# A change to a kernel

A Trainium2 kernel in raw Bass. Each change is traced through the code before it is run; then its result is given, and at the end why.

## The inputs

From the reference program:

~~~python
D_MODEL = 1024
BATCH = 1
SEQ = 128
DEPTH = 2
DEC_BATCH = 1
DEC_SEQ = 256
PAST_LEN = 128
GRID_W = 64
N_MIXERS = 2
N_LAYERS_A = (DEPTH + 1) // 2
N_LAYERS_B = DEPTH // 2
HD_A = 64
H_A = D_MODEL // (2 * HD_A)
H_B = 16
HD_B = D_MODEL // H_B
NA_KH = 8
NA_KW = 16
ROPE_BASE = 10000.0
N_GROUPS = 4
EXP_PER_GROUP = 8
N_EXPERTS = N_GROUPS * EXP_PER_GROUP
TOP_K = 2
D_EXPERT = 512
MOE_BLOCK = 128
Q_BLOCK = 128
LN_EPS = 1e-5
DEEPNORM_ALPHA = (2.0 * DEPTH) ** 0.25
DEEPNORM_BETA = (8.0 * DEPTH) ** -0.25
kernel_name = 'hybrid_diffattn_natten_hmoe_prefix_step'
_drawn_inputs = setup_inputs
def setup_inputs(seed: int = 0) -> dict:
    key = jax.random.key(seed)
    ks = jax.random.split(key, 26)
    f32 = jnp.float32
    D = D_MODEL
    def nrm(k, shape, scale):
        return jax.random.normal(k, shape, f32) * scale
    return {
        'x_prompt': nrm(ks[0], (BATCH, SEQ, D), 1.0),
        'x_sample': nrm(ks[1], (DEC_BATCH, DEC_SEQ, D), 1.0),
        'cache_a_k': nrm(ks[2], (DEC_BATCH, N_LAYERS_A, PAST_LEN, 2 * H_A, HD_A), 1.0),
        'cache_a_v': nrm(ks[3], (DEC_BATCH, N_LAYERS_A, PAST_LEN, H_A, 2 * HD_A), 1.0),
        'cache_b_k': nrm(ks[4], (DEC_BATCH, N_LAYERS_B, PAST_LEN, H_B, HD_B), 1.0),
        'cache_b_v': nrm(ks[5], (DEC_BATCH, N_LAYERS_B, PAST_LEN, H_B, HD_B), 1.0),
        'c': nrm(ks[6], (DEC_BATCH, D), 1.0),
        'c_ctx': nrm(ks[7], (D,), 1.0),
        'w_ada': nrm(ks[8], (DEPTH, D, 6 * D), 0.5 * D ** -0.5),
        'b_ada': nrm(ks[9], (DEPTH, 6 * D), 0.02),
        'ln_g': 1.0 + nrm(ks[10], (DEPTH, 2, D), 0.02),
        'ln_b': nrm(ks[11], (DEPTH, 2, D), 0.02),
        'w_qkv_a': nrm(ks[12], (N_LAYERS_A, D, 3 * D), D ** -0.5),
        'lam_a': nrm(ks[13], (N_LAYERS_A, 4, HD_A), 0.1),
        'subln_a': 1.0 + nrm(ks[14], (N_LAYERS_A, 2 * HD_A), 0.02),
        'w_o_a': nrm(ks[15], (N_LAYERS_A, D, D), DEEPNORM_BETA * D ** -0.5),
        'w_qkv_b': nrm(ks[16], (N_LAYERS_B, D, 3 * D), D ** -0.5),
        'rpb_b': nrm(ks[17], (N_LAYERS_B, H_B, 2 * NA_KH - 1, 2 * NA_KW - 1), 0.02),
        'w_o_b': nrm(ks[18], (N_LAYERS_B, D, D), DEEPNORM_BETA * D ** -0.5),
        'w_rg': nrm(ks[19], (DEPTH, D, N_GROUPS), D ** -0.5),
        'b_rg': nrm(ks[20], (DEPTH, N_GROUPS), 0.01),
        'w_re': nrm(ks[21], (DEPTH, D, N_EXPERTS), D ** -0.5),
        'b_re': nrm(ks[22], (DEPTH, N_EXPERTS), 0.01),
        'w_gate': nrm(ks[23], (DEPTH, N_EXPERTS, D, D_EXPERT), D ** -0.5),
        'w_up': nrm(ks[24], (DEPTH, N_EXPERTS, D, D_EXPERT), D ** -0.5),
        'w_down': nrm(ks[25], (DEPTH, N_EXPERTS, D_EXPERT, D), DEEPNORM_BETA * D_EXPERT ** -0.5),
    }
def setup_inputs(seed=0):
    import zlib
    import numpy as np
    out = dict(_drawn_inputs(seed))
    spreads = {}
    factors = {'cache_b_k': 6.238,
     'cache_b_v': 5.197,
     'lam_a': 8.0,
     'subln_a': 31.501,
     'rpb_b': 200.0,
     'b_rg': 54.463,
     'b_re': 64.0}
    for name, (base, spread) in spreads.items():
        noise = np.random.default_rng([zlib.crc32(name.encode()), seed]).standard_normal(out[name].shape)
        drawn = base * np.exp(spread * noise) if base else spread * noise
        out[name] = jnp.asarray(drawn.astype(out[name].dtype))
    for name, factor in factors.items():
        out[name] = (out[name] * factor).astype(out[name].dtype)
    return out
~~~

## The kernel

This version passes the check below. Parts that the changes do not touch are left out, as marked.

~~~python
from contextlib import ExitStack
import math
import numpy as np
import concourse.bass as bass
from concourse import mybir
P = 128
D = 1024
KD = D // P
NT = 3
LAYERS = 2
HEADS = 16
HD = 64
PAIRS = HEADS // 2
NE = 32
# ... lines 15 to 17 left out
TOPK = 2
G = 4
BLK = P // G
FW = DE // G
W = 2 * FW
WD = D // G
NB = (NT * P * TOPK + NE * (BLK - 1)) // BLK
NBX = NB + 2
RING = 6
HALVES = 2
GU, DN = 4, 2
POOL_CHUNKS = (3, 5)
CH = 2048
GRID_W = 64
NA_KH, NA_KW = 8, 16
ROWS = 256 // GRID_W
BM = 6
SCALE = HD ** -0.5
ALPHA = (2.0 * LAYERS) ** 0.25
EPS = 1e-5
# ... lines 38 to 47 left out
C_ID, C_POS, C_FLIP, C_TRI, C_ONE, C_IOTA, C_TOK, C_ROPE, C_WIN, C_THR, C_SPARE, C_PIECE, C_SEL, C_ZERO = np.cumsum(
# ... lines 49 to 52 left out
T_NACT = T_CUM + N_CUM
T_NBLK, T_LAST, T_ODD, T_EVEN, T_N = (T_NACT + i for i in range(1, 6))
# ... lines 55 to 81 left out
def backbone_kernel(nc, x_prompt, x_sample, cache_a_k, cache_a_v, cache_b_k, cache_b_v, c, c_ctx,
# ... lines 83 to 86 left out
    with ctx:
        def sb(name, shape, dt=F32):
            return ctx.enter_context(nc.sbuf_tensor(name, shape, dt))
# ... lines 90 to 92 left out
        def sem(name):
            return ctx.enter_context(nc.semaphore(name))
        def sem2(name):
            return [sem(f"{name}_{l}") for l in range(LAYERS)]
        cst = sb("cst", [P, C_ZERO])
        x = sb("x", [P, NT, D])
        modb = sb("modb", [P, 4, D])
        wr = sb("wr", [P, LAYERS, KD, NG + NE])
        br = sb("br", [P, LAYERS, NG + NE])
# ... lines 102 to 107 stand in the diff
        negm = sb("negm", [P, 2, 2])
        sums = sb("sums", [P, 2, 2])
        rsum = sb("rsum", [P, 2 * HEADS])
        st = sb("st", [P, 2, 6])
        mv = sb("mv", [P, NT, 2])
        var = sb("var", [P, 8])
        newt = sb("newt", [P, 8])
        rstd = sb("rstd", [P, 8])
        gatew = sb("gatew", [P, 2, NT])
        sloti = sb("sloti", [P, 2 * NT], I32)
        rowi = sb("rowi", [P, NBX], I32)
        idy = sb("idy", [P, 1], I32)
# ... lines 120 to 125 left out
        qkv, hT, qT, kT, kctx, vctx, o = overlay([
# ... lines 127 to 129 left out
        rope, t1 = overlay([("rope", [P, 4, 512], F32), ("t1", [P, D], F32)])
        (btab,) = overlay([("btab", [P, HEADS * BM * GRID_W], F32)])
        yo, xs, xg, sg, hp, hm, _, mst, mbias = overlay([
# ... lines 133 to 141 left out
        lnb = kT[:, :, :].rearrange("p k n -> p (k n)").rearrange("p (v d) -> p v d", v=4)
        rt = kT[:, :, :].rearrange("p k n -> p (k n)")
        ypair = qkv[:, :, :].rearrange("p t n -> p (t n)").rearrange("p (s d) -> p s d", d=D)
        hank = o[:, :, :].rearrange("p t n -> p (t n)")
        ps_t = ctx.enter_context(nc.psum_tensor("ps", [P, 8 * 512], F32))
        ps = ps_t[:, :].rearrange("p (b n) -> p b n", b=8)
        def tile_ps(t):
            return ps_t[:, 1024 * t:1024 * (t + 1)]
        ident = cst[:, C_ID:C_ID + P]
        ones = cst[:, C_ONE:C_ONE + P]
        tri = cst[:, C_TRI:C_TRI + P]
        mdram = nc.dram_tensor("mdram", (LAYERS, 2, 6 * D), F32).ap()
        xmod = nc.dram_tensor("xmod", (NT * P, D), F32).ap()
# ... lines 155 to 161 stand in the diff
        mt_ps, mt_rdy, hp_act, hp_dve = sem("mt_ps"), sem("mt_rdy"), sem("hp_act"), sem("hp_dve")
        mbias_ld = sem("mbias_ld")
        mblk_saved = [sem(f"mblk_saved{i}") for i in range(2)]
        mblk_ev = sem("mblk_ev")
        mod_ld, mod_used, lnb_ld = sem("mod_ld"), sem("mod_used"), sem("lnb_ld")
        lam_rdy = sem("lam_rdy")
        pad_zero, pad_done = sem("pad_zero"), sem("pad_done")
        hank_ld, flip_done, flip_used = sem("hank_ld"), sem("flip_done"), sem("flip_used")
        out_done = sem("out_done")
        ctx_ld = sem2("ctx_ld")
        h_rdy, hT_ps, hT_rdy = sem2("h_rdy"), sem2("hT_ps"), sem2("hT_rdy")
        qkv_done, qkv_ev = sem2("qkv_done"), sem2("qkv_ev")
        wo_done = sem2("wo_done")
        roped = sem("roped")
        qk_ps, qT_ev, kT_ev = sem2("qk_ps"), sem2("qT_ev"), sem2("kT_ev")
        sc_done, negm_rdy, exp_done, comb_done = sem2("sc_done"), sem2("negm_rdy"), sem2("exp_done"), sem2("comb_done")
        pT_done, pT_ev, pv_done, o_ev, o_rdy = sem2("pT_done"), sem2("pT_ev"), sem2("pv_done"), sem2("o_ev"), sem2("o_rdy")
        oT_ps, oT_rdy = sem2("oT_ps"), sem2("oT_rdy")
        xm_rdy, xmod_w, xT_ps, xT_rdy = sem2("xm_rdy"), sem2("xmod_w"), sem2("xT_ps"), sem2("xT_rdy")
        rt_pe, rt_dve, rt_act = sem2("rt_pe"), sem2("rt_dve"), sem2("rt_act")
        tab_rdy, tok_rdy = sem2("tab_rdy"), sem2("tok_rdy")
        moe_land = [[sem(f"moe_land{l}_{i}") for i in range(RING)] for l in range(LAYERS)]
        gu_used, dn_used = sem2("gu_used"), sem2("dn_used")
# ... lines 185 to 192 stand in the diff
        QKV_B = ADA1 + 3 * KD
        WO0.append(QKV_B + 12)
        MOE0 = [QKV_B, WO0[1] + WO_N]
# ... lines 196 to 208 left out
        ADA_BANK = (6, 6, 7, 7, 0, 6)
        def wait_chunk(eng, n):
            eng.wait_ge(st_land[n % RING], 16 * (n // RING + 1))
        def table(eng, col, lo, hi):
            return eng.value_load(tabi[0:1, bass.ds(col, 1)] if not isinstance(col, int) else tabi[0:1, col:col + 1],
                                  min_val=lo, max_val=hi)
        def wait_apart(eng, step, s, value):
            eng.wait_ge(s, value)
            eng.sem_inc(step, 1)
# ... lines 218 to 223 left out
        def _(sp):
            def load_ada(i, k):
                n = ada_chunk(i, k)
                lo = (i % 3) * CH
                sp.wait_ge(st_free, n + 1)
# ... lines 229 to 235 left out
            for l in range(LAYERS):
                wq = w_qkv[l].rearrange("a (k p) n -> p (a k) n", k=KD)
                for cidx in range(12):
                    n = qkv_chunk(l, cidx)
                    g, ck = cidx // 4, cidx % 4
                    sp.wait_ge(st_free, n + 1)
                    if l and cidx < RING:
                        sp.wait_ge(*taken(0, n % RING, freed))
                    sp.dma_start(raw[:, n % RING, :].rearrange("p (k n) -> p k n", k=2),
                                 wq[:, 2 * ck:2 * ck + 2, g * D:(g + 1) * D]).then_inc(st_land[n % RING], 16)
# ... lines 246 to 249 left out
                for c in range(WO_N):
                    n = WO0[l] + c
                    sp.wait_ge(st_free, n + 1)
                    sp.dma_start(raw[:, n % RING, :].rearrange("p (k n) -> p k n", k=2),
                                 wo[:, 2 * c:2 * c + 2, :]).then_inc(st_land[n % RING], 16)
                if l == 0:
                    for i in range(3, 6):
                        for k in range(KD):
                            load_ada(i, k)
# ... lines 259 to 264 stand in the diff
                def load(i):
                    at = odd + i
                    e = table(sp, T_LIST + at, 0, NE - 1)
                    base = (at % HALVES) * RING
                    freed = table(sp, T_CUM + 2 - HALVES + at, 0, NB)
                    for s in range(RING):
                        if isinstance(i, int):
                            sp.wait_ge(st_free, MOE0[l] + RING)
                        else:
                            sp.wait_ge(*taken(l, s, freed))
                            sp.wait_ge(moe_land[l][s], i * 16 + 16)
                        dst = ring[:, bass.ds(base + s, 1), :]
                        if s < GU:
                            src = (w_gate, w_up)[s % 2][l, bass.ds(e, 1)]
                            src = src.rearrange("a (p k) n -> p (a k) n", k=KD)[:, 4 * (s // 2):4 * (s // 2) + 4, :]
                            dst = dst.rearrange("p a (k n) -> p (a k) n", k=4)
                        else:
                            src = w_down[l, bass.ds(e, 1)]
                            src = src.rearrange("a (c m p) n -> p (a c) m n", c=2, m=2)[:, s - GU, :, :]
                            dst = dst.rearrange("p a (m n) -> p (a m) n", m=2)
                        sp.dma_start(dst, src).then_inc(moe_land[l][s], 16)
                load(0)
# ... lines 287 to 292 stand in the diff
                pool.dma_start(bpad[hf], consts[0:HEADS * BM, C_ZERO:C_ZERO + P]).then_inc(pad_zero, 16)
            pool.wait_ge(pad_zero, 32)
            for hf in range(2):
                pool.dma_start(bpad[hf].rearrange("(h m) n -> h m n", m=BM)[:, :, 48:48 + 2 * NA_KW - 1],
                               rpb_b[0, :, 5 - hf:5 - hf + BM, :]).then_inc(pad_done, 16)
            def rows(l, cnd, vec):
                return mdram[l, cnd:cnd + 1, vec * D:(vec + 1) * D].to_broadcast([P, D])
            def load_mod(l, stage):
                for cnd in range(2):
                    for i, vec in enumerate((3 * stage + 1, 3 * stage)):
                        pool.dma_start(modb[:, 2 * cnd + i, :], rows(l, cnd, vec)).then_inc(mod_ld, 16)
            def load_ln(l, stage):
                for cnd in range(2):
                    pool.dma_start(lnb[:, cnd, :], rows(l, cnd, 3 * stage + 2)).then_inc(lnb_ld, 16)
                for i, w in enumerate((ln_g, ln_b)):
                    pool.dma_start(lnb[:, 2 + i, :], w[l, stage:stage + 1, :].to_broadcast([P, D])).then_inc(lnb_ld, 16)
            for l in range(LAYERS):
# ... lines 310 to 312 left out
                if l == 1:
                    for r in range(2):
                        if r:
                            pool.wait_ge(flip_done, 6)
                        for hf in range(2):
                            src = bass.AP(tensor=bpad.tensor, offset=(hf * HEADS * BM + r * 8 * BM) * P,
                                          ap=[[1, 64], [P, 8 * BM], [1, GRID_W]])
                            if r == 0 and hf == 0:
                                pool.wait_ge(pad_done, 32)
                                pool.wait_ge(x_rdy[0], NT)
                            pool.dma_start(hank[64 * hf:64 * hf + 64, :].rearrange("p (a n) -> p a n", n=GRID_W),
                                           src).then_inc(hank_ld, 16)
                nk, nv = ((new_a_k, new_a_v), (new_b_k, new_b_v))[l]
                pool.wait_ge(qkv_ev[l], 6)
                pool.dma_start(nk[0, 0].rearrange("t h d -> t (h d)"), qkv[:, 0, D:2 * D]).then_inc(out_done, 16)
                pool.wait_ge(qkv_ev[l], 9)
                pool.dma_start(nv[0, 0].rearrange("t h d -> t (h d)"), qkv[:, 0, 2 * D:3 * D]).then_inc(out_done, 16)
                if l == 0:
# ... lines 331 to 337 stand in the diff
                pool.wait_ge(pv_done[l], UNITS)
                load_ln(l, 0)
                for t in range(NT):
                    pool.wait_ge(xm_rdy[l], t + 1)
                    pool.dma_start(xmod[t * P:(t + 1) * P, :], qkv[:, t, 0:D]).then_inc(xmod_w[l], 16)
                pool.wait_ge(tok_rdy[l], 1)
                pool.wait_ge(tab_rdy[l], 1)
                n_blk = table(pool, T_NBLK, 24, NB)
                pool.wait_ge(xmod_w[l], 16 * NT)
                pool.wait_ge(out_done, 32 * (l + 1))
                def gather(b):
# ... lines 349 to 351 left out
                    wait_apart(pool, pool_steps, idx_rdy[l], b + 1)
# ... lines 353 to 355 left out
                def store(b):
                    wait_apart(pool, pool_steps, yo_rdy[l], b + 2)
                    pool.tensor_copy(idy[:, :], rowi[:, bass.ds(b, 1)] if not isinstance(b, int) else rowi[:, b:b + 1])\
                        .then_inc(idy_rdy[l], 1)
                    wait_apart(pool, pool_steps, idy_rdy[l], b + 1)
                    pool.indirect_dma_start(out=ybuf.rearrange("r (j w) -> (r j) w", j=G),
                                            out_offset=bass.IndirectOffsetOnAxis(ap=idy[:, 0:1], axis=0),
                                            in_=yo[:, :], in_offset=None).then_inc(y_wr[l], 16)
                def next_gather(b):
                    pool.wait_ge(xs_rdy[l], b + 1)
# ... lines 366 to 391 stand in the diff
            small = 0
            def load(dst, src):
                nonlocal small
                act.dma_start(dst, src).then_inc(ld_small, 16)
# ... lines 396 to 399 left out
            act.dma_start(x[:, 0, :], x_prompt[0]).then_inc(ld_x, 16)
            act.dma_start(x[:, 1:3, :], x_sample[0].rearrange("(t p) d -> p t d", p=P)).then_inc(ld_x, 16)
            act.wait_ge(ld_small, small)
            act.wait_ge(cond_zero, 1)
            act.activation(cond[:, :, 0:2].rearrange("p k c -> p c k"), condr[:, :, :], ACT.Silu).then_inc(cond_rdy, 1)
            load(lamb[:, :], lam_a.rearrange("a f d -> a (f d)").to_broadcast([P, 4 * HD]))
# ... lines 406 to 414 stand in the diff
                    act.wait_ge(mblk_ev, i + 1)
                    lo = (i % 3) * CH
# ... lines 417 to 422 stand in the diff
                act.activation(hT[:, k, P:3 * P].rearrange("p (t n) -> p t n", t=2),
                               ps_t[:, 1024:3072].rearrange("p (t k n) -> p k t n", t=2, k=KD)[:, k],
                               ACT.Identity, bias=modT[:, 0, 1, k:k + 1], scale=modT[:, 1, 1, k:k + 1]).then_inc(hp_act, 1)
            def load_wr(dst, src):
                act.dma_start(dst, src).then_inc(ld_wr, 16)
            for l in range(LAYERS):
                for w, lo, hi in ((w_rg, 0, NG), (w_re, NG, NG + NE)):
                    rows = w[l].rearrange("(j r h b) n -> b r j h n", j=G, h=2, b=G)
                    for b in range(G):
                        for j in range(G):
                            load_wr(wr[b * BLK:(b + 1) * BLK, l, 2 * j:2 * j + 2, lo:hi], rows[b, :, j])
# ... lines 434 to 437 left out
            def take_transposed(dst, done, ready, tiles=range(NT)):
                for t in tiles:
                    act.wait_ge(done, t + 1)
                    act.activation(dst[:, :, t * P:(t + 1) * P], tile_ps(t).rearrange("p (k n) -> p k n", k=KD),
# ... lines 442 to 448 stand in the diff
                            act.wait_ge(qkv_done[l], 2 * g + t + 1)
                        else:
                            act.wait_ge(st_free, RING + qkv_chunk(l, 4 * g + 3) + 1)
                        act.activation(qkv[:, t, g * D:(g + 1) * D], tile_ps(t), ACT.Copy).then_inc(qkv_ev[l], 1)
                    if l == 0 and g < 2:
                        take_ada(1 + g)
                for j in range(PAIRS):
                    act.wait_ge(qk_ps[l], 2 * j + 1)
                    act.activation(qT[:, j, :], ps[:, 4 + 2 * (j % 2), 0:NT * P], ACT.Copy, scale=SCALE).then_inc(qT_ev[l], 1)
                def exps(u):
# ... lines 459 to 464 left out
                    for h in range(2):
                        ins = act.activation(e[:, h, 0:n], ps[:, 2 * (u % 2) + h, 0:n], ACT.Exp,
                                             bias=negm[:, u % 2, h:h + 1], accum_out=sums[:, u % 2, h:h + 1])
                    ins.then_inc(exp_done[l], 1)
                def take_pT(u):
# ... lines 470 to 473 left out
                    if l == 0:
                        act.activation(probT[u % 2][:, 0, 0:n], ps[:, 4 + u % 2, 0:n], ACT.Copy).then_inc(pT_ev[l], 1)
                    else:
                        act.activation(probT[u % 2][:, :, 0:n], ps[:, 4:6, 0:n], ACT.Copy).then_inc(pT_ev[l], 1)
# ... lines 478 to 494 left out
                n_blk = table(act, T_NBLK, 24, NB)
                def body(b):
# ... lines 497 to 499 left out
                    act.activation(hm[:, :, :], ps[:, 3, 0:P].rearrange("p (j n) -> p j n", j=G), ACT.Copy)\
                        .then_inc(hm_rdy[l], 1)
                if l == 0:
                    take_ada(5)
# ... lines 504 to 509 stand in the diff
            pe.sem_inc(st_free, RING)
            for l in range(LAYERS):
                pe.sem_inc(gu_used[l], 2)
                pe.sem_inc(dn_used[l], 2)
                for s in range(RING):
                    pe.sem_inc(moe_land[l][s], 16)
            pe.wait_ge(cond_rdy, 1)
            def ada_wave(i, k):
                if k == 0:
                    pe.wait_ge(mbias_ld, 16 * (i + 1))
                    for j in range(G):
                        mm(ps[j * BLK:(j + 1) * BLK, ADA_BANK[i], :], cst[0:G, C_SEL + j * BLK:C_SEL + (j + 1) * BLK],
# ... lines 522 to 524 left out
                for j in range(G):
                    ins = mm(ps[j * BLK:(j + 1) * BLK, ADA_BANK[i], :], cond[:, k, :],
                             raw[:, n % RING, j * 512:(j + 1) * 512], start=False, stop=(k == KD - 1))
                ins.then_inc(st_free, 1)
            def by_stride(a, k):
                return a.rearrange("p (c k) -> p k c", k=KD)[:, k, :]
            def by_run(a, k):
                return a[:, k * P:(k + 1) * P]
            def transpose_tiles(src, ready, done, rows=by_stride, tiles=range(NT)):
                for t in tiles:
                    pe.wait_ge(ready, t + 1)
                    for k in range(KD):
                        ins = nc.tensor.transpose(tile_ps(t)[:, k * P:(k + 1) * P], rows(src(t), k), ident)
                    ins.then_inc(done, 1)
            def project(lhs, nk, k0, slot, last, tile_done):
                for kk in range(nk):
                    k = k0 + kk
                    for t in range(NT):
                        for hf in range(2):
                            ins = mm(ps[:, 2 * t + hf, :], lhs[:, k, t * P:(t + 1) * P],
                                     raw[:, slot, kk * D + hf * 512:kk * D + (hf + 1) * 512],
                                     start=(k == 0), stop=(k == KD - 1))
                        if tile_done is not None and last and kk == nk - 1 and t < NT - 1:
                            ins.then_inc(tile_done, 1)
                ins.then_inc(st_free, 1)
            pe.wait_ge(ld_x, 32)
            for t in range(NT):
                for k in range(KD):
# ... lines 553 to 570 stand in the diff
                    for ck in range(4):
                        n = qkv_chunk(l, 4 * g + ck)
                        wait_chunk(pe, n)
                        project(hT, 2, 2 * ck, n % RING, ck == 3, qkv_done[l])
                        if l == 0 and g < 2:
                            for kk in (2 * ck, 2 * ck + 1):
                                ada_wave(1 + g, kk)
# ... lines 578 to 585 left out
                if l == 0:
                    pe.wait_ge(roped, 4)
                    pe.wait_ge(mblk_ev, 3)
# ... lines 589 to 592 left out
                for j in range(PAIRS):
# ... lines 594 to 597 left out
                    for t in range(NT):
                        ins = nc.tensor.transpose(ps[:, bq, t * P:(t + 1) * P], qkv[:, t, j * P:(j + 1) * P], ident)
                    ins.then_inc(qk_ps[l], 1)
                    kin = [qkv[:, 0, D + j * P:D + (j + 1) * P], kctx[:, j * P:(j + 1) * P],
                           qkv[:, 1, D + j * P:D + (j + 1) * P], qkv[:, 2, D + j * P:D + (j + 1) * P]]
                    for i in range(4):
                        ins = nc.tensor.transpose(ps[:, bk, i * P:(i + 1) * P], kin[i], ident)
                    ins.then_inc(qk_ps[l], 1)
# ... lines 606 to 612 left out
                def scores(u):
# ... lines 614 to 617 left out
                    for h in range(2):
                        ins = mm(ps[:, 2 * (u % 2) + h, 0:keys[t]],
                                 qT[HD * h:HD * (h + 1), j, t * P:(t + 1) * P],
                                 kT[HD * h:HD * (h + 1), j, key0[t]:key0[t] + keys[t]], start=True, stop=not biased)
                    if biased:
                        m0 = (2 - 2 * (t - 1)) * GRID_W
                        for h in range(2):
                            at = (2 * j + h) * BM * GRID_W + m0
                            ins = mm(ps[:, 2 * (u % 2) + h, P:keys[t]], ident, btab[:, at:at + ROWS * GRID_W],
                                     start=False, stop=True)
                    ins.then_inc(sc_done[l], 1)
                def transpose_prob(u):
# ... lines 630 to 633 left out
                    for h in range(maps):
                        for i in range(nk):
                            ins = nc.tensor.transpose(ps[:, 4 + (u % 2 if l == 0 else h), i * P:(i + 1) * P],
                                                      prob[u % 2][:, h, i * P:(i + 1) * P], ident)
                    ins.then_inc(pT_done[l], 1)
                def attend(u):
# ... lines 640 to 645 left out
                    for h in range(maps):
                        lo = j * P + h * w
                        for i in range(nk):
                            ins = mm(tile_ps(3)[:, lo:lo + w], probT[u % 2][:, h, i * P:(i + 1) * P], values(t, i, lo, lo + w),
# ... lines 650 to 662 left out
                def wo_tile(t):
                    for c in range(WO_N):
# ... lines 665 to 667 left out
                        for kk in range(2):
                            k = 2 * c + kk
                            for hf in range(2):
                                ins = mm(ps[:, 2 * t + hf, :], oT[:, k, t * P:(t + 1) * P],
# ... lines 672 to 680 left out
                def logits(t):
                    pe.wait_ge(xT_rdy[l], t + 1)
                    for k in range(KD):
                        ins = mm(ps[:, 6, t * w36:(t + 1) * w36], hT[:, k, t * P:(t + 1) * P], wr[:, l, k, :],
# ... lines 685 to 690 left out
                if l == 0:
                    pe.wait_ge(ld_wr, 16 * LAYERS * (2 * G * G + 2))
# ... lines 693 to 709 left out
                for t in range(NT):
                    ins = mm(ps[0:NE, 5, 0:1], a_all[:, t, :], ones[:, 0:1], start=(t == 0), stop=(t == NT - 1))
                ins.then_inc(rt_pe[l], 1)
# ... lines 713 to 720 left out
                mm(ps[0:1, 2, T_NBLK:T_NBLK + 1], rt[0:NE, 600:601], ones[0:NE, 0:1], start=True, stop=True)\
                    .then_inc(rt_pe[l], 1)
                pe.wait_ge(rt_dve[l], 5)
                for i in range(2 * NT):
                    ins = mm(ps[:, 1, 0:NBX], rt[:, 2400 + i * P:2400 + (i + 1) * P],
# ... lines 726 to 731 stand in the diff
                pe.wait_ge(tok_rdy[l], 1)
                n_act = table(pe, T_NACT, 2, NE)
                even = table(pe, T_EVEN, 0, 1)
                def gate_up(b, slot, landed):
                    pe.wait_ge(xs_rdy[l], b + 1)
                    for half in range(2):
# ... lines 738 to 740 left out
                        for kk in range(4):
                            k = 4 * half + kk
                            for j in range(G):
                                at = kk * DE + j * FW
                                ins = mm(ps[j * BLK:(j + 1) * BLK, 1, 0:W].rearrange("p (a n) -> p a n", a=2), xs[:, k, :],
                                         w[:, :, at:at + FW], start=(k == 0), stop=(k == KD - 1))
                        ins.then_inc(gu_used[l], 1)
                def transpose_h(b):
                    pe.wait_ge(hp_rdy[l], b + 1)
                    nc.tensor.transpose(ps[:, 3, 0:P], hp[:, :], ident).then_inc(ht_done[l], 1)
                def down(b, slot, landed):
                    pe.wait_ge(hm_rdy[l], b + 1)
                    pe.wait_ge(yo_rdy[l], b + 1)
                    for c in range(2):
                        pe.wait_ge(moe_land[l][GU + c], landed)
                        for q in range(2):
                            for j in range(G):
                                ins = mm(ps[j * BLK:(j + 1) * BLK, 5, 0:WD], hm[:, 2 * c + q, :],
                                         ring[:, slot + GU + c, q * D + j * WD:q * D + (j + 1) * WD],
                                         start=(c + q == 0), stop=(c + q == 2))
                        ins.then_inc(dn_used[l], 1)
                with pe.Fori(0, n_act // HALVES) as pair:
                    for half in range(HALVES):
                        at = pair * HALVES + half
                        landed = (at + even) * 16 + 16
                        first = table(pe, T_CUM + 1 + at, 0, NB)
                        end = table(pe, T_CUM + 2 + at, 1, NB)
# ... lines 768 to 772 left out
        def _(dve):
            v = nc.vector
            def chain(ins):
                dve.drain()
                return ins
# ... lines 778 to 792 stand in the diff
            v.tensor_reduce(lam[:, 0:2], lv[:, :, 0, :], AX, ALU.add).then_inc(lam_rdy, 1)
            chain(v.tensor_scalar(subg[:, :], subg[:, :], 1.0 - LAM_INIT, None, ALU.mult))
            dve.wait_ge(lam_rdy, 2)
            chain(v.tensor_tensor(lam[:, 0:1], lam[:, 2:3], lam[:, 3:4], ALU.subtract))
# ... lines 797 to 805 left out
            def rsqrt(r, a, tmp):
                guess(r, a)
                for _ in range(3):
# ... lines 809 to 815 stand in the diff
                    chain(v.scalar_tensor_tensor(modb[:, sc, :], modb[:, sc, :], 1.0, lnb[:, 2, :], ALU.add, ALU.mult))
            def layer_norm_rows(l):
                dve.wait_ge(lnb_ld, 64 * (2 * l + 1))
                for t in range(NT):
                    sc = 0 if t == 0 else 2
# ... lines 821 to 824 left out
                    chain(v.tensor_tensor(t1[:, :], tile_ps(t), lnb[:, 0 if t == 0 else 1, :], ALU.mult))
                    chain(v.scalar_tensor_tensor(x[:, t, :], x[:, t, :], ALPHA, t1[:, :], ALU.mult, ALU.add))
                    for i in range(2):
                        v.bn_stats(st[:, i, :], x[:, t, i * 512:(i + 1) * 512])
                    dve.drain()
                    chain(v.bn_aggr(mv[:, t, :], st[:, :, :].rearrange("p a b -> p (a b)")))
                    chain(v.tensor_scalar(var[:, 0:1], mv[:, t, 1:2], EPS, None, ALU.add))
                    rsqrt(rstd[:, 0:1], var[:, 0:1], newt[:, 0:1])
                    chain(v.tensor_scalar(x[:, t, :], x[:, t, :], mv[:, t, 0:1], rstd[:, 0:1], ALU.subtract, ALU.mult))
                    chain(v.tensor_tensor(t1[:, :], x[:, t, :], modb[:, sc, :], ALU.mult))
                    v.tensor_tensor(qkv[:, t, 0:D].rearrange("p (j b r) -> p j r b", j=G, b=KD),
                                    t1[:, :].rearrange("p (j r b) -> p j r b", j=G, b=KD),
                                    modb[:, sc + 1, :].rearrange("p (j r b) -> p j r b", j=G, b=KD),
                                    ALU.add).then_inc(xm_rdy[l], 1)
                    dve.drain()
                    scale_rows(t)
                dve.sem_inc(mod_used, 1)
# ... lines 842 to 870 stand in the diff
                        dve.wait_ge(qkv_ev[l], 3 * (g + 1))
                        for t in range(1, NT):
                            hv = qkv[:, t, g * D:(g + 1) * D].rearrange("p (h a b j) -> p h a b j", a=2, b=2, j=16)\
# ... lines 874 to 887 left out
                            dve.drain()
                else:
                    dve.wait_ge(mblk_saved[0], 64)
                    dve.wait_ge(mblk_saved[1], 96)
# ... lines 892 to 900 left out
                def maxima(u):
                    t, j = u // PAIRS, u % PAIRS
                    n = keys[t]
                    sc = ps[:, 2 * (u % 2):2 * (u % 2) + 2, :]
                    dve.wait_ge(sc_done[l], u + 1)
                    v.tensor_reduce(negm[:, u % 2, :], sc[:, :, 0:n], AX, ALU.max, negate=True).then_inc(negm_rdy[l], 1)
# ... lines 907 to 1056 left out
                dve.drain()
# ... lines 1058 to 1061 left out
                dve.drain()
                dve.sem_inc(rt_dve[l], 1)
# ... lines 1064 to 1066 left out
                v.tensor_scalar(tabi[:, T_LAST:T_ODD], ps[0:1, 2, T_NBLK:T_LAST], odd[0:1], -1.0, ALU.add, ALU.add)
                v.tensor_copy(tabi[:, T_ODD:T_EVEN], odd[0:1])
                chain(v.tensor_scalar(tabi[:, T_EVEN:T_N], odd[0:1], -1.0, 1.0, ALU.mult, ALU.add))
                dve.sem_inc(tab_rdy[l], 1)
# ... lines 1071 to 1075 left out
                chain(v.tensor_tensor(half, half, val, ALU.add))
                chain(v.tensor_scalar(rowi[:, :], half, float(G), cst[:, C_PIECE:C_PIECE + 1], ALU.mult, ALU.add))
                chain(v.tensor_scalar(half, val, float(NT * P), float(NT * P), ALU.is_ge, ALU.mult))
# ... lines 1079 to 1090 stand in the diff
                    later = not isinstance(b, int)
                    dve.wait_ge(gath[l], b * 16 + 16)
                    if not (not later and b == 0):
# ... lines 1094 to 1098 left out
                def take_y(b):
                    dve.wait_ge(dn_used[l], b * 2 + 4)
                    if not (isinstance(b, int) and b == 0):
                        dve.wait_ge(y_wr[l], b * 16)
# ... lines 1103 to 1105 left out
                    take_x(b + 1)
                    take_y(b)
                take_x(0)
# ... lines 1109 to 1122 stand in the diff
_OUTS = [(1, 128, 1024), (1, 256, 1024), (1, 1, 128, 16, 64), (1, 1, 128, 8, 128), (1, 1, 128, 16, 64),
         (1, 1, 128, 16, 64)]
def kernel(**inputs):
# ... lines 1126 to 1143 left out
~~~

## The check

Each version is built for the chip and then run in the instruction-level simulator with its race detector on. The run must end, and the outputs must be finite and agree with the reference within bounds. A version can fail by a data race, a semaphore race, a deadlock, NaN or inf, wrong values, a read of memory that it has not written, or a refusal by the build. The simulator fills memory that was never written with NaN and refuses most reads of bytes that still belong to an earlier tile.

## Change 1, to the kernel above

~~~diff
--- before.py
+++ after.py
@@ -102,6 +102,8 @@
         condr = sb("condr", [P, 2, KD])
         cond = sb("cond", [P, KD, BLK])
         modT = sb("modT", [P, 2, 2, KD])
+        lnc = sb("lnc", [P, 2, KD])
+        nmr = sb("nmr", [P, NT])
         lamb = sb("lamb", [P, 4 * HD])
         lam = sb("lam", [P, 4])
         subg = sb("subg", [P, P])
@@ -155,7 +157,7 @@
         ybuf = nc.dram_tensor("ybuf", (TOPK * NT * P + BLK, D), F32).ap()
         bpad = nc.dram_tensor("bpad", (2, HEADS * BM, P), F32).ap()
         ld_small = sem("ld_small")
-        ld_x, ld_wr, cond_zero = sem("ld_x"), sem("ld_wr"), sem("cond_zero")
+        ld_x, ld_wr, cond_zero, lnc_ld = sem("ld_x"), sem("ld_wr"), sem("cond_zero"), sem("lnc_ld")
         st_land = [sem(f"st_land{i}") for i in range(RING)]
         st_free = sem("st_free")
         cond_rdy = sem("cond_rdy")
@@ -185,8 +187,9 @@
         idx_rdy, idy_rdy, gath = sem2("idx_rdy"), sem2("idy_rdy"), sem2("gath")
         xs_rdy, hp_rdy, ht_done, sg_rdy, hm_rdy = sem2("xs_rdy"), sem2("hp_rdy"), sem2("ht_done"), sem2("sg_rdy"), sem2("hm_rdy")
         yo_rdy, y_wr = sem2("yo_rdy"), sem2("y_wr")
-        pool_steps, pe_steps = sem("pool_steps"), sem("pe_steps")
-        yg_ld, x_rdy = sem2("yg_ld"), sem2("x_rdy")
+        pool_steps, sp_steps = sem("pool_steps"), sem("sp_steps")
+        yg_ld = [[sem(f"yg_ld{l}_{t}") for t in range(NT)] for l in range(LAYERS)]
+        x_rdy, y_half, nmr_rdy, rt_free = sem2("x_rdy"), sem2("y_half"), sem("nmr_rdy"), sem2("rt_free")
         QKV_A = KD
         WO0 = [QKV_A + 12 + 2 * KD]
         ADA1 = WO0[0] + WO_N
@@ -259,6 +262,7 @@
                 sp.wait_ge(tab_rdy[l], 1)
                 n_act = table(sp, T_NACT, 2, NE)
                 odd = table(sp, T_ODD, 0, 1)
+                n_blk = table(sp, T_NBLK, 24, NB)
                 if HALVES == 2:
                     sp.wait_ge(xmod_w[l], 16 * NT)
                     sp.wait_ge(out_done, 32 * (l + 1))
@@ -287,6 +291,15 @@
                 with sp.Fori(1, n_act - odd) as i:
                     load(i)
                 freed = table(sp, T_CUM + n_act, 0, NB)
+                wait_apart(sp, sp_steps, y_wr[l], n_blk * 16)
+                for t in range(NT):
+                    sp.dma_start(ypair[:, 2 * t:2 * t + 2, :],
+                                 ybuf[0:2 * NT * P, :].rearrange("(s t p) d -> p t s d", s=TOPK, p=P)[:, t])\
+                        .then_inc(yg_ld[l][t], 16)
+            for t in range(NT):
+                sp.wait_ge(x_rdy[1], t + 1)
+                dst = y_prompt[0] if t == 0 else y_sample[0, (t - 1) * P:t * P, :]
+                sp.dma_start(dst, x[:, t, :]).then_inc(out_done, 16)
         @block.gpsimd
         def _(pool):
             for hf in range(2):
@@ -331,7 +344,7 @@
                     pool.wait_ge(mblk_saved[0], 32)
                     pool.wait_ge(mblk_saved[1], 32)
                 else:
-                    pool.wait_ge(mod_used, 2)
+                    pool.wait_ge(mod_used, 1)
                     pool.wait_ge(mblk_saved[0], 64)
                     pool.wait_ge(mblk_saved[1], 96)
                 load_mod(l, 1)
@@ -366,26 +379,17 @@
                     gather(b + 1)
                 gather(0)
                 next_gather(0)
-                if l == 0:
-                    pool.wait_ge(mod_used, 1)
-                    pool.wait_ge(mblk_saved[1], 64)
-                    load_mod(1, 0)
                 next_gather(1)
                 store(0)
                 with pool.Fori(1, n_blk) as b:
                     next_gather(b + 1)
                     store(b)
+                pool.wait_ge(rt_free[l], 1)
+                load_ln(l, 1)
                 wait_apart(pool, pool_steps, gath[l], n_blk * 16 + 32)
                 wait_apart(pool, pool_steps, y_wr[l], n_blk * 16)
-                load_ln(l, 1)
-                pool.dma_start(ypair[:, 0:2 * NT, :], ybuf[0:2 * NT * P, :].rearrange("(s p) d -> p s d", p=P))\
-                    .then_inc(yg_ld[l], 16)
                 if l == 0:
                     pool.wait_ge(x_rdy[0], NT)
-            for t in range(NT):
-                pool.wait_ge(x_rdy[1], t + 1)
-                dst = y_prompt[0] if t == 0 else y_sample[0, (t - 1) * P:t * P, :]
-                pool.dma_start(dst, x[:, t, :]).then_inc(out_done, 16)
             pool.wait_ge(out_done, 16 * (4 + NT))
         @block.scalar
         def _(act):
@@ -406,9 +410,9 @@
             load(subg[:, :], subln_a.to_broadcast([P, P]))
             def take_ada(i):
                 act.wait_ge(st_free, RING + ada_chunk(i, KD - 1) + 1)
-                if i == 2:
-                    act.wait_ge(mt_ps, 1)
-                elif i > 2:
+                if i == 2 or i == 5:
+                    act.wait_ge(mt_ps, 1 + i // 5)
+                if i > 2:
                     act.wait_ge(mblk_saved[i % 2], 32 * ((i - 1) // 2))
                 act.activation(mst[:, i % 2, :], ps[:, ADA_BANK[i], :], ACT.Copy).then_inc(mblk_ev, 1)
                 if i:
@@ -417,6 +421,12 @@
                     for c in range(2):
                         act.dma_start(mdram[i // 3, c, lo:lo + CH].rearrange("(j n) -> j n", j=G), mst[c:P:BLK, i % 2, :])\
                             .then_inc(mblk_saved[i % 2], 16)
+                if i == 3:
+                    for r, w in enumerate((ln_g, ln_b)):
+                        act.dma_start(mst[2 + r:2 * BLK:BLK, 1, :], w[0, 1].rearrange("(j n) -> j n", j=2)).then_inc(lnc_ld, 16)
+            def take_h(t, k):
+                return act.activation(hT[:, k, t * P:(t + 1) * P], tile_ps(t)[:, k * P:(k + 1) * P], ACT.Identity,
+                                      bias=modT[:, 0, min(t, 1), k:k + 1], scale=modT[:, 1, min(t, 1), k:k + 1])
             take_ada(0)
             act.wait_ge(mt_rdy, 1)
             for k in range(KD):
@@ -442,7 +452,10 @@
                                    ACT.Copy).then_inc(ready, 1)
             for l in range(LAYERS):
                 if l:
-                    take_transposed(hT, hT_ps[l], hT_rdy[l])
+                    for t in range(NT):
+                        act.wait_ge(hT_ps[l], t + 1)
+                        for k in range(KD if t < NT - 1 else KD // 2):
+                            take_h(t, k).then_inc(hp_act, 1)
                 for g in range(3):
                     for t in range(NT):
                         if t < NT - 1:
@@ -504,6 +517,14 @@
                 body(0)
                 with act.Fori(1, n_blk) as b:
                     body(b)
+                for t in range(NT):
+                    act.wait_ge(yg_ld[l][t], 16)
+                    act.activation(o[:, t, :], ypair[:, 2 * t, :], ACT.Copy, scale=gatew[:, 0, t:t + 1]).then_inc(y_half[l], 1)
+                if l == 0:
+                    act.wait_ge(nmr_rdy, 1)
+                    for t in range(2):
+                        act.activation(x[:, t, :], x[:, t, :], ACT.Identity, bias=nmr[:, t:t + 1], scale=rstd[:, t:t + 1])\
+                            .then_inc(h_rdy[1], 1)
         @block.tensor
         def _(pe):
             mm = nc.tensor.matmul
@@ -553,18 +574,21 @@
                     nc.tensor.transpose(tile_ps(t)[:, k * P:(k + 1) * P], by_run(x[:, t, :], k), ident)
             for k in range(KD):
                 ada_wave(0, k)
+            def turn_mod(i, bank):
+                for kk in range(4):
+                    ins = nc.tensor.transpose(ps[:, bank, kk * P:(kk + 1) * P], mst[:, i, kk * P:(kk + 1) * P], ident)
+                ins.then_inc(mt_ps, 1)
             pe.wait_ge(mblk_ev, 1)
-            for kk in range(4):
-                ins = nc.tensor.transpose(ps[:, 7, kk * P:(kk + 1) * P], mst[:, 0, kk * P:(kk + 1) * P], ident)
-            ins.then_inc(mt_ps, 1)
+            turn_mod(0, 7)
             for l in range(LAYERS):
                 if l == 0:
                     pe.wait_ge(hp_act, KD)
                     pe.wait_ge(hp_dve, KD)
                 else:
                     pe.wait_ge(mblk_ev, 6)
-                    transpose_tiles(lambda t: qkv[:, t, 0:D], h_rdy[l], hT_ps[l], by_run)
-                    pe.wait_ge(hT_rdy[l], NT)
+                    transpose_tiles(lambda t: x[:, t, :], h_rdy[l], hT_ps[l], by_run)
+                    pe.wait_ge(hp_act, 3 * KD + KD // 2)
+                    pe.wait_ge(hp_dve, KD + KD // 2)
                 for g in range(3):
                     if g:
                         pe.wait_ge(qkv_ev[l], 3 * g)
@@ -726,6 +750,9 @@
                              rt[:, 3200 + i * NBX:3200 + (i + 1) * NBX], start=(i == 0), stop=(i == 2 * NT - 1))
                 ins.then_inc(rt_pe[l], 1)
                 if l == 0:
+                    pe.wait_ge(mblk_ev, 5)
+                    pe.wait_ge(lnc_ld, 32)
+                    turn_mod(1, 0)
                     for k in range(KD):
                         ada_wave(5, k)
                 pe.wait_ge(tab_rdy[l], 1)
@@ -778,15 +805,20 @@
             v.memset(cond[:, :, :], 0.0).then_inc(cond_zero, 1)
             for l in range(LAYERS):
                 dve.sem_inc(yo_rdy[l], 1)
+            def take_mod(bank):
+                mt = ps[:, bank, :].rearrange("p (k v h c) -> p v c h k", k=4, v=2, h=2)
+                v.tensor_copy(modT[:, 0, :, :].rearrange("p c (h k) -> p c h k", h=2), mt[:, 0, 0:2])
+                v.tensor_scalar(modT[:, 1, :, :].rearrange("p c (h k) -> p c h k", h=2), mt[:, 1, 0:2], 1.0, None, ALU.add)
+                dve.drain()
+            def take_h(t, k):
+                c = min(t, 1)
+                v.tensor_scalar(hT[:, k, t * P:(t + 1) * P], tile_ps(t)[:, k * P:(k + 1) * P], modT[:, 1, c, k:k + 1],
+                                modT[:, 0, c, k:k + 1], ALU.mult, ALU.add).then_inc(hp_dve, 1)
             dve.wait_ge(mt_ps, 1)
-            mt = ps[:, 7, :].rearrange("p (k v h c) -> p v c h k", k=4, v=2, h=2)
-            v.tensor_copy(modT[:, 0, :, :].rearrange("p c (h k) -> p c h k", h=2), mt[:, 0, 0:2])
-            v.tensor_scalar(modT[:, 1, :, :].rearrange("p c (h k) -> p c h k", h=2), mt[:, 1, 0:2], 1.0, None, ALU.add)
-            dve.drain()
+            take_mod(7)
             dve.sem_inc(mt_rdy, 1)
             for k in range(KD):
-                v.tensor_scalar(hT[:, k, 0:P], tile_ps(0)[:, k * P:(k + 1) * P], modT[:, 1, 0, k:k + 1],
-                                modT[:, 0, 0, k:k + 1], ALU.mult, ALU.add).then_inc(hp_dve, 1)
+                take_h(0, k)
             dve.wait_ge(ld_small, 16 * (3 + 2))
             lv = lamb[:, :].rearrange("p (a b d) -> p a b d", a=2, b=2)
             chain(v.tensor_tensor(lv[:, :, 0, :], lv[:, :, 0, :], lv[:, :, 1, :], ALU.mult))
@@ -809,7 +841,7 @@
                     newton(r, a, tmp)
             def fold(l, stage):
                 dve.wait_ge(lnb_ld, 64 * (2 * l + stage + 1))
-                dve.wait_ge(mod_ld, 64 * (2 * l + stage + 1))
+                dve.wait_ge(mod_ld, 64 * (l + 1))
                 for sc in (0, 2):
                     chain(v.scalar_tensor_tensor(t1[:, :], modb[:, sc, :], 1.0, lnb[:, 3, :], ALU.add, ALU.mult))
                     v.tensor_tensor(modb[:, sc + 1, :], t1[:, :], modb[:, sc + 1, :], ALU.add)
@@ -842,29 +874,26 @@
             def scale_rows(t):
                 chain(v.tensor_tensor(x[:, t, :], x[:, t, :], lnb[:, 2, :], ALU.mult))
                 chain(v.tensor_tensor(x[:, t, :], x[:, t, :], lnb[:, 3, :], ALU.add))
-            def layer_norm(l, stage, src, ready):
-                dve.wait_ge(lnb_ld, 64 * (2 * l + stage + 1))
-                for t in range(NT):
-                    chain(v.tensor_tensor(t1[:, :], src(t), lnb[:, 0 if t == 0 else 1, :], ALU.mult))
-                    chain(v.scalar_tensor_tensor(x[:, t, :], x[:, t, :], ALPHA, t1[:, :], ALU.mult, ALU.add))
-                    for i in range(2):
-                        v.bn_stats(st[:, i, :], x[:, t, i * 512:(i + 1) * 512])
-                    dve.drain()
-                    chain(v.bn_aggr(mv[:, t, :], st[:, :, :].rearrange("p a b -> p (a b)")))
-                chain(v.tensor_scalar(var[:, 0:NT], mv[:, :, 1], EPS, None, ALU.add))
-                rsqrt(rstd[:, 0:NT], var[:, 0:NT], newt[:, 0:NT])
-                for t in range(NT):
-                    chain(v.tensor_scalar(x[:, t, :], x[:, t, :], mv[:, t, 0:1], rstd[:, t:t + 1], ALU.subtract, ALU.mult))
-                    if ready is not None:
-                        sc = 0 if t == 0 else 2
-                        chain(v.tensor_tensor(qkv[:, t, 0:D], x[:, t, :], modb[:, sc, :], ALU.mult))
-                        v.tensor_tensor(qkv[:, t, 0:D], qkv[:, t, 0:D], modb[:, sc + 1, :], ALU.add).then_inc(ready, 1)
-                if ready is not None:
-                    dve.drain()
-                    dve.sem_inc(mod_used, 1)
-                for t in range(NT):
-                    scale_rows(t)
-                    dve.sem_inc(x_rdy[l], 1)
+            def spread(l, lo, hi):
+                chain(v.tensor_scalar(var[:, lo:hi], mv[:, lo:hi, 1], EPS, None, ALU.add))
+                rsqrt(rstd[:, lo:hi], var[:, lo:hi], newt[:, lo:hi])
+            def take_experts(l, t):
+                dve.wait_ge(y_half[l], t + 1)
+                chain(v.scalar_tensor_tensor(o[:, t, :], ypair[:, 2 * t + 1, :], gatew[:, 1, t:t + 1], o[:, t, :],
+                                             ALU.mult, ALU.add))
+                if t == 0:
+                    dve.wait_ge(lnb_ld, 64 * (2 * l + 2))
+                chain(v.tensor_tensor(t1[:, :], o[:, t, :], lnb[:, 0 if t == 0 else 1, :], ALU.mult))
+                chain(v.scalar_tensor_tensor(x[:, t, :], x[:, t, :], ALPHA, t1[:, :], ALU.mult, ALU.add))
+                for i in range(2):
+                    v.bn_stats(st[:, i, :], x[:, t, i * 512:(i + 1) * 512])
+                dve.drain()
+                chain(v.bn_aggr(mv[:, t, :], st[:, :, :].rearrange("p a b -> p (a b)")))
+            def finish(t):
+                chain(v.scalar_tensor_tensor(t1[:, :], x[:, t, :], mv[:, t, 0:1], lnb[:, 2, :], ALU.subtract, ALU.mult))
+                v.scalar_tensor_tensor(x[:, t, :], t1[:, :], rstd[:, t:t + 1], lnb[:, 3, :], ALU.mult, ALU.add)\
+                    .then_inc(x_rdy[1], 1)
+                dve.drain()
             for l in range(LAYERS):
                 if l == 0:
                     for g in range(2):
@@ -1079,12 +1108,23 @@
                 chain(v.tensor_tensor(val, val, half, ALU.subtract))
                 chain(v.tensor_scalar(val, val, 0.0, float(G), ALU.max, ALU.mult))
                 v.tensor_scalar(toki[:, :], val, cst[:, C_PIECE:C_PIECE + 1], None, ALU.add).then_inc(tok_rdy[l], 1)
+                if l == 0:
+                    dve.wait_ge(mt_ps, 2)
+                    v.tensor_copy(lnc[:, :, :].rearrange("p c (h k) -> p c h k", h=2),
+                                  ps[:, 0, :].rearrange("p (k v h c) -> p v c h k", k=4, v=2, h=2)[:, 0, 2:4])
+                    take_mod(0)
+                    for c in range(2):
+                        tm = newt[:, :]
+                        chain(v.tensor_tensor(tm, modT[:, 1, c, :], lnc[:, 1, :], ALU.mult))
+                        v.tensor_tensor(modT[:, 0, c, :], modT[:, 0, c, :], tm, ALU.add)
+                        chain(v.tensor_tensor(modT[:, 1, c, :], modT[:, 1, c, :], lnc[:, 0, :], ALU.mult))
                 dve.wait_ge(rt_act[l], 1)
                 chain(v.tensor_reduce(col(9, NT), rx[:, :, 0:NG], AX, ALU.add))
                 chain(v.tensor_scalar(col(12, NT), rx[:, :, NG], 1.0, None, ALU.add))
                 chain(v.tensor_tensor(col(9, NT), col(9, NT), col(12, NT), ALU.mult))
                 chain(v.reciprocal(gatew[:, 0, :], col(9, NT)))
                 chain(v.tensor_tensor(gatew[:, 1, :], gatew[:, 0, :], rx[:, :, NG], ALU.mult))
+                dve.sem_inc(rt_free[l], 1)
                 dve.wait_ge(tab_rdy[l], 1)
                 n_blk = table(dve, T_NBLK, 24, NB)
                 def take_x(b):
@@ -1109,14 +1149,28 @@
                 body(0)
                 with dve.Fori(1, n_blk) as b:
                     body(b)
-                if l == 0:
-                    fold(l, 1)
-                dve.wait_ge(yg_ld[l], 16)
-                for t in range(NT):
-                    chain(v.tensor_scalar(o[:, t, :], ypair[:, t, :], gatew[:, 0, t:t + 1], None, ALU.mult))
-                    chain(v.scalar_tensor_tensor(o[:, t, :], ypair[:, NT + t, :], gatew[:, 1, t:t + 1], o[:, t, :],
-                                                 ALU.mult, ALU.add))
-                layer_norm(l, 1, lambda t: o[:, t, :], h_rdy[1] if l == 0 else None)
+                take_experts(l, 0)
+                take_experts(l, 1)
+                spread(l, 0, 2)
+                if l == 0:
+                    v.scalar_tensor_tensor(nmr[:, 0:2], mv[:, 0:2, 0], -1.0, rstd[:, 0:2], ALU.mult, ALU.mult)\
+                        .then_inc(nmr_rdy, 1)
+                    take_experts(l, 2)
+                    spread(l, 2, 3)
+                    v.tensor_scalar(x[:, 2, :], x[:, 2, :], mv[:, 2, 0:1], rstd[:, 2:3], ALU.subtract, ALU.mult)\
+                        .then_inc(h_rdy[1], 1)
+                    dve.wait_ge(hT_ps[1], NT)
+                    for k in range(KD // 2, KD):
+                        take_h(2, k)
+                    for t in range(NT):
+                        scale_rows(t)
+                        dve.sem_inc(x_rdy[l], 1)
+                else:
+                    finish(0)
+                    finish(1)
+                    take_experts(l, 2)
+                    spread(l, 2, 3)
+                    finish(2)
 _INS = ['x_prompt', 'x_sample', 'cache_a_k', 'cache_a_v', 'cache_b_k', 'cache_b_v', 'c', 'c_ctx', 'w_ada', 'b_ada',
         'ln_g', 'ln_b', 'w_qkv_a', 'lam_a', 'subln_a', 'w_o_a', 'w_qkv_b', 'rpb_b', 'w_o_b', 'w_rg', 'b_rg', 'w_re',
         'b_re', 'w_gate', 'w_up', 'w_down']
~~~

### Trace

1. The diff in order.
 - New `lnc`, `nmr`. New semaphores `lnc_ld`, `sp_steps`, `y_half`, `nmr_rdy`, `rt_free`; `yg_ld` becomes one per layer and tile.
 - SP: reads `T_NBLK`, loads `ypair` in three parts after `y_wr`, stores the outputs.
 - Pool: loses `load_mod(1, 0)`, the `ypair` load and the output stores; `mod_used` wait 2 becomes 1; `load_ln(l, 1)` moves before the `gath`/`y_wr` waits, behind `rt_free`.
 - ACT: `take_ada` waits change; layer norm rows are loaded into `mst` slot 1; `take_h` for layer 1; `o = ypair*gatew`; normalises x tiles 0 and 1 with `h_rdy[1]`.
 - PE: `turn_mod(1, 0)` into bank 0; layer 1 transposes read `x`; new `hp_act`/`hp_dve` totals.
 - DVE: `take_mod`, `take_h`, folded `modT`, `take_experts`, `spread`, `finish`; normalises x tile 2 with `h_rdy[1]`.

2. `mst` slot 1. `take_ada(3)` copies into it, waits `mblk_ev` 4, stores partitions c, c+32, and so on for c = 0, 1, then loads `mst[2 + r:2 * BLK:BLK, 1, :]`, which is partitions 2, 34 for r = 0 and 3, 35 for r = 1. The stores do not touch those rows. PE waits `mblk_ev` 5 and `lnc_ld` 32 (two DMAs of 16). `take_ada(5)` overwrites the slot only after `mt_ps` 1 + 5//5 = 2 and `mblk_saved[1]` 32*2 = 64. All ordered.

3. Indices of the turned block. Column kk*128 + j*32 + c is viewed as (k v h c): j = 2v + h. Shift is j = 0, 1 (v = 0), scale is j = 2, 3 (v = 1). `[:, 0, 2:4]` picks rows 2, 3 of j = 0, 1, so `lnc[:, 0]` is g and `lnc[:, 1]` is b. The fold gives shift + (1+scale)*b and (1+scale)*g, which matches scaling a normalised x. `tm = newt[:, :]` is [P, 8], as KD = 8, and each dependent pair has a drain.

4. Bank 0 for `turn_mod(1, 0)`. `ADA_BANK[4]` is 0, and `mblk_ev` 5 means that wave 4 was copied out. Wave 5 goes to bank 6, and expert work uses banks 1, 3, 5. DVE reads bank 0 after `mt_ps` 2, and the next printed write there is the layer 1 transpose, which comes after `h_rdy`. No collision.

5. Counts of `mod_ld`. Loads are now `load_mod(0, 1)` = 64 and `load_mod(1, 1)` = 128; `fold(l, 0)` waits 64*(l+1). `mod_used` is 1 after `layer_norm_rows(0)`, the last reader of layer 0's `modb`. These agree.

6. `ypair`. SP waits `y_wr[l]` at `n_blk * 16`, so all experts' results have landed. `ypair[:, 2t + s]` takes ybuf row s*384 + t*128 + p, and readers use 2t and 2t+1. SP had waited `xmod_w` and `out_done`, so the DMAs that read the old `qkv` are done under the printed `HALVES = 2`. DVE reads 2t+1 after `y_half` t+1, which ACT raises after `yg_ld[l][t]` 16.

7. Can `load_ln(l, 1)` before the `gath` wait hurt? `lnb` and `rt` share `kT`. `rt_free` follows the last printed `rx` reads, and the load sits after Pool's block loop in its stream. Whether `t1` shares bytes with `xg`, whose last gathers may still be landing, depends on the overlay lines left out; nothing printed shows it.

8. Layer 1 `hT`. `hp_act`: 8 from layer 0, then 8 + 8 + 4 = 28, and PE waits 3*8 + 4 = 28. `hp_dve`: 8 + 4 = 12, as waited. For tile 2, ACT takes k = 0..3 (bank 4) and DVE k = 4..7 (bank 5). The Trainium skill's PSUM page makes two engines on one bank and quadrant a collision; here the banks differ. `scale_rows` writes x only after `hT_ps[1]` reaches 3, so PE has read every tile.

9. `nmr` and `rstd`. ACT waits `nmr_rdy`; the bias is -mean*rstd and the scale rstd. DVE's later `spread(l, 2, 3)` touches column 2 only. No overlap.

10. `h_rdy[1]`: who raises it, and in which order? ACT, in layer 0: `act.activation(x[:, t, :], ...).then_inc(h_rdy[1], 1)` for t = 0, 1. DVE: `v.tensor_scalar(x[:, 2, :], ...).then_inc(h_rdy[1], 1)`. PE, in `transpose_tiles`: `pe.wait_ge(ready, t + 1)` for t = 0, 1, 2, each followed by reads of `x[:, t, :]`. The old code raised all three on DVE in tile order.

11. Is DVE's increment held behind ACT's two? ACT's order: `y_half` 1, 2, 3, wait `nmr_rdy`, x tile 0, x tile 1. DVE's order: `take_experts(0)`, `take_experts(1)`, `spread(0, 2)`, `nmr_rdy`, `take_experts(2)` (waits `y_half` 3), `spread(2, 3)`, x tile 2. The only ACT events that DVE waits for in this stretch are `y_half` 1, 2 and 3, which ACT raises before it starts on x tile 0. DVE's first wait that implies ACT's normalisation is `hT_ps[1]` at NT, which follows its own increment. So no edge runs from ACT's increments to DVE's.

12. Run the possible orders. ACT, ACT, DVE gives 1, 2, 3 and is right. DVE first gives 1 with tile 2 ready: PE's wait for 1 passes and reads x tile 0 while ACT may still be writing it. ACT, DVE, ACT lets the wait for 2 pass with x tile 1 unfinished. The waits for 1 and 2 can therefore be met by different increments. DVE's long chain for tile 2 makes the good order likely in time, but the Trainium skill's overview describes the engines as unsynchronized, ordered only through semaphores; duration is no order.

13. Remaining: the output stores follow `x_rdy[1]`; `out_done` ends at 16*(4 + 3), as Pool waits. No wait cycle appears: `turn_mod` needs only ACT's copy and loads, and SP's `y_wr` wait follows its last expert load.

14. Weighing. Indices, totals and banks hold. The fault is `h_rdy[1]`, raised by two engines without an order while PE waits on partial counts. In the likely timing the values come out right, so a checker of semaphores should object rather than a comparison of outputs. The data race on x tile 0 or 1 is a consequence of the same ambiguous wait. The forecast is a semaphore race.

Verdict before the run: it fails with a semaphore race (chance of passing: 8 in 100).

### Result

The version failed with a semaphore race.

~~~text
SemaphoreRace: DVE (I-4933) increments semaphore 134:h_rdy_1 from 2 to 3 and is not ordered after PE (I-2908)'s wait for it >= 1, which can be met by Activation (I-1420) (incremented it to 1) and also by this update: on hardware the wait may pass after either.
~~~

## Trying a fix

Steps 10 to 12 found this: DVE (I-4933) takes `h_rdy_1` from 2 to 3 unordered after PE (I-2908)'s wait for 1, which Activation (I-1420) should meet. The repair can put DVE's increment behind both of Activation's; one DVE wait does so without changing any count.

~~~diff
--- before.py
+++ after.py
@@ -1158,4 +1158,5 @@
                     take_experts(l, 2)
                     spread(l, 2, 3)
+                    dve.wait_ge(h_rdy[1], 2)
                     v.tensor_scalar(x[:, 2, :], x[:, 2, :], mv[:, 2, 0:1], rstd[:, 2:3], ALU.subtract, ALU.mult)\
                         .then_inc(h_rdy[1], 1)
~~~

With the wait, only ACT can supply 1 and 2, and DVE's increment follows both, so PE's waits each have one meaning. No cycle arises: ACT needs only `y_half`'s inputs and `nmr_rdy`, which DVE raises earlier, and PE is not in that path. The total stays 3. The remaining risk is a fault hidden behind the first, such as left-out overlays under `ypair` or `t1` while the last gathers land; the moved waits make that possible but not likely. Chance of passing: 85 in 100.

The patched version stopped with an error in the simulator.

~~~text
RuntimeError: Attempt to update semaphore #130 out_done but it's being used by a software dma
~~~

### A second try, on top of the first

The semaphore race on `h_rdy_1` is no longer reported; a second fault, which it hid, now shows. The message says that `out_done` (semaphore #130) is updated while it belongs to a software DMA. Pool raises `out_done` by the four `nk` and `nv` stores, which are software DMAs. The change moved the output stores to SP but left `.then_inc(out_done, 16)` on them, so hardware DMAs update the same semaphore. Pool's wait for 64 in layer 1 orders the counts but does not change the owner. The repair needs a semaphore of its own for SP's three stores, and final waits split into 16 * 4 and 16 * NT. Moving the stores back to Pool would undo the change. No other printed semaphore is shared between a Pool DMA and another engine.

~~~diff
--- before.py
+++ after.py
@@ -170,5 +170,5 @@
         pad_zero, pad_done = sem("pad_zero"), sem("pad_done")
         hank_ld, flip_done, flip_used = sem("hank_ld"), sem("flip_done"), sem("flip_used")
-        out_done = sem("out_done")
+        out_done, y_out = sem("out_done"), sem("y_out")
         ctx_ld = sem2("ctx_ld")
         h_rdy, hT_ps, hT_rdy = sem2("h_rdy"), sem2("hT_ps"), sem2("hT_rdy")
@@ -300,5 +300,5 @@
                 sp.wait_ge(x_rdy[1], t + 1)
                 dst = y_prompt[0] if t == 0 else y_sample[0, (t - 1) * P:t * P, :]
-                sp.dma_start(dst, x[:, t, :]).then_inc(out_done, 16)
+                sp.dma_start(dst, x[:, t, :]).then_inc(y_out, 16)
         @block.gpsimd
         def _(pool):
@@ -391,5 +391,6 @@
                 if l == 0:
                     pool.wait_ge(x_rdy[0], NT)
-            pool.wait_ge(out_done, 16 * (4 + NT))
+            pool.wait_ge(out_done, 16 * 4)
+            pool.wait_ge(y_out, 16 * NT)
         @block.scalar
         def _(act):
~~~

Only Pool's four stores now raise `out_done`, to 64, which matches every printed wait on it; SP's three raise `y_out` to 48, which Pool awaits last. The new semaphore shifts later numbers by one; counting the printed ones from 130 leaves the last near 243, below 256. Layer 1's last steps may not have been compared yet, so a hidden race or value fault there is the main risk, though the trace's indices and totals hold. Chance of passing: 87 in 100.

The patched version passed the check.

The run confirms both patches together: neither message returns and the outputs agree. It tests neither hunk alone, and the patched version was not run on a chip. The first patch cures the race on `h_rdy[1]`; the second takes SP's stores off the semaphore that Pool's software DMAs use. The first gives up an overlap: DVE's normalisation of `x[:, 2, :]` now waits until ACT has finished tiles 0 and 1. A separate semaphore for tile 2, awaited by PE, would keep that overlap.

## Why change 1 failed

The rule that decides the first fault is in the message: a wait must not be one that an unordered update can also meet. Before the change DVE alone raised `h_rdy[1]`, in tile order, so its own stream gave each partial count one meaning.

The second rule is in the second message: the simulator refuses an update, from elsewhere, of a semaphore that a software DMA uses. Right totals and an ordered wait do not lift that. The Trainium skill's DMA page asks for a dedicated semaphore, whereas SP's stores would share `out_done` with Pool's. Before the change the output stores were also Pool's.

A chip can be harmed by the first fault: no semaphore holds DVE's increment behind ACT's, so PE could transpose `x[:, 0, :]` before ACT has normalised it. DVE's longer chain makes that order unlikely; not run on a chip. For the second fault no harm on a chip is shown. SP issues its three stores after it has waited for `out_done` at 64, and Pool's last wait for 112 needs all seven stores, so by the counts no wait is met early. There the second patch may do no more than satisfy the check.

The trace in hindsight. Steps 10 to 12 decided the first fault. The counts hold on recounting: `hp_act` 8 + 8 + 8 + 4 = 28, `hp_dve` 8 + 4 = 12, `mblk_saved[1]` 64. The trace named no second fault: step 13 counted `out_done` to its right total but did not ask which kind of DMA raises it, though step 1 lists the stores as moved from Pool to SP. Step 7 left the overlay of `t1` and `xg` open because those lines are left out; step 5 rests on an unprinted call of `fold(l, 0)`. The edits of both tries leave these two places alone and the patched version passes the check, which clears them for the simulator only.

To carry over. When a change splits the producers of one counted semaphore over two engines while a consumer still waits on partial counts, look for an edge that orders each increment that a wait does not count after that wait, or after the increments that it counts. A longer instruction chain is not such an edge. When a change moves a DMA to another engine, ask also whether its semaphore is still raised by software DMAs elsewhere; a right total does not settle that.
